# A change to a kernel

A Trainium2 kernel in raw Bass. Each change is traced through the code before it is run; then its result is given, and at the end why.

## The inputs

From the reference program:

~~~python
D_MODEL = 1024
BATCH = 1
SEQ = 512
DEPTH = 1
EPS = 1e-6
CHUNK = 128
SSD_INNER = D_MODEL
SSD_HEADDIM = 64
SSD_HEADS = SSD_INNER // SSD_HEADDIM
SSD_GROUPS = 2
SSD_STATE = 128
SSD_CONV = 4
SSD_CONV_DIM = SSD_INNER + 2 * SSD_GROUPS * SSD_STATE
LRU_WIDTH = D_MODEL
LRU_BLOCKS = 4
LRU_BLOCK = LRU_WIDTH // LRU_BLOCKS
LRU_CONV = 4
LRU_C = 8.0
RET_HEADS = 4
RET_QK_DIM = D_MODEL // (2 * RET_HEADS)
RET_V_DIM = D_MODEL // RET_HEADS
RET_WIDTH = RET_HEADS * RET_V_DIM
ROPE_BASE = 10000.0
FFN_DIM = 3 * D_MODEL
FFN_CONV = 3
N_BRANCHES = 3
IN_SPLITS = (SSD_INNER, SSD_CONV_DIM, SSD_HEADS, LRU_WIDTH, LRU_WIDTH,
             RET_HEADS * RET_QK_DIM, RET_HEADS * RET_QK_DIM, RET_WIDTH, RET_WIDTH,
             N_BRANCHES * D_MODEL)
IN_PROJ_DIM = sum(IN_SPLITS)
DEPTH_2 = 2
N_A_LAYERS = DEPTH_2 // 2
N_B_LAYERS = DEPTH_2 - N_A_LAYERS
D_FF = 2816
FFN_HALF = 0.5
MEM_TOKENS = 256
MEM_HEADS = 4
MEM_HEAD_DIM = 64
MEM_WIDTH = MEM_HEADS * MEM_HEAD_DIM
def setup_inputs(seed=0):
    out = dict(first_inputs(seed))
    for name, value in second_inputs(seed + 1).items():
        if name != "x":
            out[name + "_2"] = value
    return out
def setup_inputs(seed=0):
    import zlib
    import numpy as np
    out = dict(_drawn_inputs(seed))
    spreads = {}
    factors = {'ssd_conv_b': 2.708,
     'ssd_norm': 3.94,
     'lru_b_a': 8.0,
     'lru_b_i': 8.0,
     'norm_ffn': 2.726,
     'ffn_conv_b': 3.8,
     'mem_norm_g_2': 8.0,
     'g_mem_q_2': 8.0,
     'g_mem_k_2': 8.0,
     'g_q_lora_2': 8.0,
     'g_q_nope_2': 8.0,
     'g_q_rope_2': 8.0,
     'kv_norm_g_2': 8.0,
     'g_ckv_2': 8.0,
     'g_k_nope_2': 8.0,
     'g_k_rope_2': 8.0}
    for name, (base, spread) in spreads.items():
        noise = np.random.default_rng([zlib.crc32(name.encode()), seed]).standard_normal(out[name].shape)
        drawn = base * np.exp(spread * noise) if base else spread * noise
        out[name] = __import__('jax').numpy.asarray(drawn.astype(out[name].dtype))
    for name, factor in factors.items():
        out[name] = (out[name] * factor).astype(out[name].dtype)
    return out
~~~

## The kernel

This version passes the check below. Parts that the changes do not touch are left out, as marked.

~~~python
from contextlib import ExitStack
import numpy as np
import concourse.bass as bass
from concourse import mybir
F32 = mybir.dt.float32
F32R = mybir.dt.float32r
I32 = mybir.dt.int32
ALU = mybir.AluOpType
ACT = mybir.ActivationFunctionType
AX = mybir.AxisListType
P = 128
S = 512
D = 1024
DT = D // P
# ... lines 15 to 28 left out
MLA_HEADS, QK_DIM = 6, 192
# ... lines 30 to 78 left out
UQ_PANEL, UQ_TILE = (2, 3, 4, 6, 5), (4, 5, 8, 9, 12, 13, 15, 16, 14)
# ... lines 80 to 82 left out
SMALL_NORMS = [("ckv", 2, 2 * P, S, (0, 1, 2, 3)), ("krope", 1, 64, S, (0, 1, 2, 3)),
# ... lines 84 to 101 left out
VECS = [
# ... lines 103 to 106 left out
    ("g_q_nope_2", 1), ("g_q_rope_2", 1), ("kv_norm_g_2", 8), ("g_ckv_2", 2), ("g_k_nope_2", 1), ("g_k_rope_2", 1),
# ... lines 108 to 111 left out
MATS = ["ident", "ones", "upper", "neg_lower", "half_turn", "ones64"]
# ... lines 113 to 139 left out
    def columns(self, k, side, which, e=None):
# ... lines 141 to 157 left out
def build(nc, A, out):
    with ExitStack() as ctx:
        def sb(stack, name, shape, dt=F32):
            return stack.enter_context(nc.sbuf_tensor(name, shape, dt))
        def sem(name):
            return ctx.enter_context(nc.semaphore(name))
        raw = sb(ctx, "raw", [P, RAW, KB * P])
        w_hi = sb(ctx, "w_hi", [P, HL, KB * P], F32R)
        w_lo = sb(ctx, "w_lo", [P, HL, KB * P], F32R)
        h_hi = sb(ctx, "h_hi", [P, DT, S], F32R)
        h_lo = sb(ctx, "h_lo", [P, DT, S], F32R)
        x = sb(ctx, "x", [P, DT, S])
        stage = sb(ctx, "stage", [P, 2, S])
        tmp = sb(ctx, "tmp", [P, 4, S])
        cpad = sb(ctx, "cpad", [P, 2, S + 4])
        acc = sb(ctx, "acc", [P, S])
        rstd = sb(ctx, "rstd", [P, S])
# ... lines 175 to 181 stand in the diff
                xb = sb(r1, "xb", [P, DT, S])
                xb_hi = sb(r1, "xb_hi", [P, DT, S], F32R)
                xb_lo = sb(r1, "xb_lo", [P, DT, S], F32R)
            with ExitStack() as r1:
                xbc = sb(r1, "xbc", [P, XBC, S])
# ... lines 187 to 223 left out
        with ExitStack() as two:
            ckv = sb(two, "ckv", [P, 2, S])
            krope = sb(two, "krope", [P, 1, S])
# ... lines 227 to 229 left out
            with ExitStack() as m:
# ... lines 231 to 242 left out
                with ExitStack() as a:
# ... lines 244 to 247 left out
                    q_nope = sb(a, "q_nope", [P, MLA_HEADS, S])
                    k_nope = sb(a, "k_nope", [P, MLA_HEADS, S])
                    v_mla = sb(a, "v_mla", [P, CH, MLA_HEADS * P])
                    with ExitStack() as b:
                        mem_x1 = sb(b, "mem_x1", [P, DT, MEM])
                    with ExitStack() as b:
                        q_rope = sb(b, "q_rope", [P, MLA_HEADS // 2, S])
# ... lines 255 to 257 left out
        ps = ctx.enter_context(nc.psum_tensor("ps", [P, 8, S], F32))
# ... lines 259 to 268 left out
        rope2, angle, turns = cpad[:, :, 4:], ckv[:, 0], ckv[:, 1]
# ... lines 270 to 305 left out
        drained = sem("drained")
        posted = sem("posted")
        conv_done = sem("conv_done")
        dve_step = sem("dve_step")
# ... lines 310 to 314 left out
        aux_done = sem("aux_done")
        aux_used = sem("aux_used")
# ... lines 317 to 344 left out
        sin_done = sem("sin_done")
# ... lines 346 to 350 left out
        act_squared = sem("act_squared")
# ... lines 352 to 366 left out
        mem_pairs = PairedHeads(mem_sems, MEM_HEADS // 2, 2, 2 * mem_first.steps, MEM_HEADS // 2, lambda q: MEM, MEM_D ** -0.5,
                                mem_probs, mem_p_tok, 80, lambda t: (h_hi[:, MLA_HEADS + t], h_lo[:, MLA_HEADS + t]))
        mla_pairs = PairedHeads(mla_sems, MLA_HEADS // 2, 1, 0, 0, lambda q: P * (q + 1), QK_DIM ** -0.5,
# ... lines 370 to 374 left out
        def score_bank(at_step, side):
            return SCORES[at_step % 2][side]
# ... lines 377 to 385 left out
        IDENT, ONES = mat["ident"], mat["ones"]
# ... lines 387 to 394 left out
        def vcol(name, c, i=None, step=0):
            return col(vec, VCOL[name] + c, i, step)
# ... lines 397 to 424 left out
        block = ctx.enter_context(nc.Block())
# ... lines 426 to 458 left out
        def _(pool):
# ... lines 460 to 487 left out
            pool.dma_start(krope[:, 0].bitcast(I32), A["positions"].to_broadcast([P, S])).then_inc(side_loaded, 16)
# ... lines 489 to 497 left out
        def _(pe):
# ... lines 499 to 509 left out
            def bank_free(t, i=None, step=0):
                if t >= BANKS:
                    pe.wait_ge(drained, at(t - BANKS + 1, i, step))
# ... lines 513 to 552 left out
            def norm_sum(ready, value, cols=S, tiles=DT):
                pe.wait_ge(ready, value)
                if aux[0]:
                    pe.wait_ge(aux_used, aux[0])
# ... lines 557 to 566 left out
            def aux_tile():
                if aux[0] >= 4:
                    pe.wait_ge(aux_used, aux[0] - 3)
                if norms[0]:
                    pe.wait_ge(rms_done, norms[0])
                aux[0] += 1
                return ps[:, AUX + (aux[0] - 1) % 4]
            sum_at, spread_at = {}, {}
            def sums(*names):
                for name in names:
# ... lines 577 to 585 left out
                    mm.then_inc(aux_done, 1)
                    sum_at[name] = aux[0]
            def spread_norms(*names):
                for name in names:
                    n = NORM[name]
                    pe.wait_ge(aux_used, sum_at[name])
# ... lines 592 to 599 left out
                    mm.then_inc(aux_done, 1)
                    spread_at[name] = aux[0]
            def normalised(name):
                pe.wait_ge(aux_used, spread_at[name])
            def memory_sum(value):
                pe.wait_ge(acc_ready, value)
                nc.tensor.matmul(aux_tile()[:, 0:MEM], ONES, acc[:, 0:MEM], start=True, stop=True).then_inc(aux_done, 1)
            def round_sums(r):
                dst, heads = aux_tile(), len(ROUNDS[r])
                ones = ONES[:, 0:32] if by_head(r) else mat["ones64"][:, 48:80]
                pe.wait_ge(act_squared, DT + heads * r + heads)
                for j in range(heads):
                    mm = nc.tensor.matmul(dst[32 * j:32 * j + 32, :], ones, square_slot[square_of(r, j)], start=True, stop=True)
                mm.then_inc(aux_done, 1)
                sum_at[r] = aux[0]
            def round_spread(r):
                pe.wait_ge(aux_used, sum_at[r])
                dst = [aux_tile() for _ in ROUNDS[r]]
                wide = P if by_head(r) else 64
                for first in range(0, P, wide):
                    for j in range(len(ROUNDS[r])):
# ... lines 621 to 623 left out
                        if first + wide == P:
                            mm.then_inc(aux_done, 1)
# ... lines 626 to 665 left out
            for b in range(LRU_BLOCKS):
# ... lines 667 to 669 left out
                for m in range(4):
                    if b:
                        pe.wait_ge(drained, t + m - 5)
# ... lines 673 to 676 left out
                for j in range(2):
                    pe.wait_ge(lo_of(n + 1 + j), split_count(n + 1 + j))
                    pe.wait_ge(drained, t + j - 7 if b >= 2 else st.t)
# ... lines 680 to 691 left out
            for g in range(SSD_GROUPS):
                dst = aux_tile()
# ... lines 694 to 696 left out
                mm.then_inc(aux_done, 1)
            for g in range(SSD_GROUPS):
                dst = aux_tile()
                for c in range(CH - 1):
                    mm = nc.tensor.transpose(dst[:, P * c:P * c + P], xbc[:, 8 + g, P * c:P * c + P], IDENT)
                mm.then_inc(aux_done, 1)
            br1_tiles(2, 4)
            pe.wait_ge(acs_ready, 1)
            dst = aux_tile()
# ... lines 706 to 708 left out
            mm.then_inc(aux_done, 1)
            turned = aux[0]
            br1_tiles(4, 6)
            pe.wait_ge(aux_used, turned)
            nc.tensor.matmul(aux_tile()[:, 0:64], IDENT[:, P - 1:P].to_broadcast([P, P]), acs_tok, start=True, stop=True)\
                .then_inc(aux_done, 1)
# ... lines 715 to 720 left out
            def xs_turned(first, last):
                for j in range(first, last):
                    dst = aux_tile()
                    for c in range(CH):
                        mm = nc.tensor.transpose(dst[:, P * c:P * c + P], xbc[:, j, P * c:P * c + P], IDENT)
                    mm.then_inc(aux_done, 1)
# ... lines 727 to 773 left out
            pe.wait_ge(aux_used, aux[0])
# ... lines 775 to 816 left out
            pe.wait_ge(aux_used, aux[0])
# ... lines 818 to 867 left out
            def memory_turned(v_in, j, ready):
                pe.wait_ge(*ready)
                dst = aux_tile()
                for c in range(MEM // P):
                    mm = nc.tensor.transpose(dst[:, P * c:P * c + P], v_in[:, j, P * c:P * c + P], IDENT)
                mm.then_inc(aux_done, 1)
# ... lines 874 to 890 left out
            for j in range(2):
                memory_turned(mem_vt, j, (drained, ST["mem0"].t + 3 + j))
            conv_part(ST["conv"], 1)
            round_spread(0)
            def first_scores(k):
                if k:
                    pe.wait_ge(mem_first.exp_done, mem_first.count(k - 1, 1))
                else:
                    pe.wait_ge(aux_used, aux[0])
# ... lines 900 to 932 left out
            for j in range(5):
                tile_part(st.n + j, st.t + j, h_hi, h_lo, 0, 1, KB, ready=new_x("s1a_out") if j == 0 else None)
                if j == 0:
                    late_sum()
                    sums("ckv", "krope")
                if j == 1:
# ... lines 939 to 944 stand in the diff
                pe.wait_ge(lo_of(n), split_count(n))
                pe.wait_ge(lat_ready, 1)
                for m in range(4):
                    bank_free(t + m)
                    for k in range(2):
                        mm = three(bank(t + m), *blocks(n, 2 * m + k), lat_hi[:, k], lat_lo[:, k], k == 0, k == 1)
                mm.then_inc(panel_done, 1)
                if g == 0:
# ... lines 953 to 960 stand in the diff
                    bank_free(t)
                    pe.wait_ge(drained, ST["ukv"].t + 2 * hd + 2)
                    for c in range(CH):
                        mm = nc.tensor.transpose(bank(t)[:, P * c:P * c + P], q_nope[:, hd, P * c:P * c + P], IDENT)
                    mm.then_inc(v_turned, 1)
# ... lines 966 to 968 left out
            def uq_gemm(g):
# ... lines 970 to 972 left out
                for m in range(min(2, 9 - 2 * g)):
                    t = st.t + UQ_TILE[2 * g + m]
# ... lines 975 to 984 left out
            uq_gemm(0)
            v_turned_tiles(2)
            round_spread(2)
            round_sums(3)
# ... lines 989 to 1004 stand in the diff
            def mla_scores(k, dst):
                j, w, q = mla_pairs.pair(k), mla_pairs.width(k), mla_pairs.queries(k)
                for side in range(2):
                    nc.tensor.matmul(dst[side][:, 0:w], q_nope[:, 2 * j + side, q], k_nope[:, 2 * j + side, 0:w],
                                     start=True, stop=False)
                for side in range(2):
                    nc.tensor.matmul(dst[side][:, 0:w], q_rope[side_rows(side), j, q], krope[side_rows(side), 0, 0:w],
# ... lines 1012 to 1015 left out
            def pair_scores(at_step):
                a, k = STEPS[at_step]
                if at_step >= 2:
                    before, kb = STEPS[at_step - 2]
                    pe.wait_ge(before.exp_done, before.count(kb, 1))
                dst = score_bank(at_step, 0), score_bank(at_step, 1)
# ... lines 1022 to 1025 left out
            def pair_turned(at_step):
                a, k = STEPS[at_step]
                for side in range(2):
                    if at_step:
                        before, kb = STEPS[at_step - 1]
# ... lines 1031 to 1045 left out
            def pair_values(at_step):
                a, k = STEPS[at_step]
# ... lines 1048 to 1050 left out
                    mla_values_of(k)
            pe.wait_ge(drained, ST["wo1"].t)
            normalised(3)
            pair_scores(0)
            pair_scores(1)
# ... lines 1056 to 1063 stand in the diff
            for at_step, (a, k) in enumerate(STEPS):
                if at_step == 2:
                    pe.wait_ge(aux_used, last_norms)
                if at_step + 2 < len(STEPS):
                    pair_scores(at_step + 2)
                if at_step:
                    pair_values(at_step - 1)
                pair_turned(at_step)
            gemm("wo1", h_hi, h_lo, (mla_pairs.pv_taken, lambda k: min(k + 1, MLA_HEADS)),
                 more=(mem_pairs.pv_taken, lambda k: mem_pairs.t0 + k - MLA_HEADS + 1 if k >= MLA_HEADS else 0),
# ... lines 1074 to 1076 left out
        def _(act):
# ... lines 1078 to 1086 left out
            def drain(n, t, dst, i=None, step=0, tstep=0, func=ACT.Copy, rows=slice(0, P), cols=S, bias=0.0, scale=1.0, src=None):
                act.wait_ge(panel_done, at(n + 1, i, step))
                src = bank(t) if src is None else src
                nc.scalar.activation(dst, src[rows, 0:cols], func, bias=bias, scale=scale).then_inc(drained, 1)
# ... lines 1091 to 1121 left out
            def round_squares(r, *tiles):
                for j, tile in enumerate(tiles):
                    nc.scalar.activation(square_slot[square_of(r, j)], tile, ACT.Square).then_inc(act_squared, 1)
            def round_root(r):
                aux[0] += 1
                act.wait_ge(aux_done, aux[0])
                nc.scalar.activation(rows_rstd[r % 2], ps[0:96, AUX + (aux[0] - 1) % 4], ACT.Sqrt, bias=eps_col[0:96],
                                     scale=1.0 / (P if by_head(r) else 64)).then_inc(rows_rooted, 1)
            def roots(*names):
                for name in names:
                    n = NORM[name]
                    aux[0] += 1
                    act.wait_ge(aux_done, aux[0])
                    nc.scalar.activation(small[:, n.stats], ps[:, AUX + (aux[0] - 1) % 4, 0:n.stats.stop - n.stats.start],
                                         ACT.Sqrt, bias=eps_col, scale=1.0 / n.dim).then_inc(small_rms, 1)
            def memory_hi(l, mem, hi):
                for k in range(DT):
                    nc.scalar.activation(hi[:, k], mem[:, k], ACT.Copy, scale=vcol("mem_norm_g_2", 8 * l + k))\
                        .then_inc(mem_cast, 1)
            def memory_root():
                aux[0] += 1
                act.wait_ge(aux_done, aux[0])
# ... lines 1144 to 1164 left out
            for k in range(DT):
                act.wait_ge(x_loaded[k // 2], 16)
                nc.scalar.activation(u_hi[:, k], x[:, k], ACT.Copy, scale=vcol("norm_mix", k)).then_inc(u_cast, 1)
# ... lines 1168 to 1170 left out
            for k in range(DT):
                if k == DT // 2:
                    split(2)
                nc.scalar.activation(x_squares[k], x[:, k], ACT.Square).then_inc(act_squared, 1)
# ... lines 1175 to 1177 left out
            nc.scalar.activation(small[0:16, 8:9], vcol("ssd_a_log", 0)[0:16], ACT.Exp).then_inc(sp_exp, 1)
# ... lines 1179 to 1183 left out
            for j in range(DT):
# ... lines 1185 to 1190 left out
                if j == 1:
                    act.wait_ge(drained, st.t)
# ... lines 1193 to 1199 left out
            for b in range(LRU_BLOCKS):
                n, t = st.n + 3 * b, st.t + 6 * b
                split(n + 2)
                for m in range(2):
# ... lines 1204 to 1209 left out
                    act.wait_ge(drained, t + 2 * m + 1)
# ... lines 1211 to 1241 left out
            drain(n, t, decay[0:16, 0], func=ACT.Identity, rows=slice(0, 16), bias=vcol("ssd_dt_bias", 0)[0:16])
# ... lines 1243 to 1253 left out
            act.wait_ge(aux_used, aux[0] - DT)
# ... lines 1255 to 1258 left out
            def pair_out(p):
                dst = stage_slot(st.s + p)
                act.wait_ge(y_done, 2 * p + 2)
                nc.scalar.activation(dst, bank(st.t + (2 + 2 * p if p < DT - 2 else DT + p)), ACT.Copy).then_inc(drained, 1)
# ... lines 1263 to 1290 left out
            act.wait_ge(drained, st.t + st.tiles)
            st = ST["v"]
            def v_drains(half, first, last):
                for c in range(first, last):
# ... lines 1295 to 1298 left out
                    nc.scalar.activation(v_tok[:, c, S * half:S * half + S], bank(st.t + 4 * half + c), ACT.Copy)\
                        .then_inc(drained, 1)
# ... lines 1301 to 1334 left out
            def ret_drains(hd):
# ... lines 1336 to 1338 left out
                for j in range(2):
                    act.wait_ge(ret_done, 2 * hd + j + 1)
                    nc.scalar.activation(ret_out[hd % 2][j], bank(st.t + ret_tile(hd, j)), ACT.Copy).then_inc(drained, 1)
# ... lines 1342 to 1379 left out
            def silus(name, first=None):
                gates(name, ACT.Silu, lambda c, i: act.wait_ge(drained, at(ST[name].t + 2 * c + 1, i, 4)), first)
# ... lines 1382 to 1404 left out
            act.wait_ge(drained, ST["mem0"].t + 2)
# ... lines 1406 to 1422 left out
            nc.scalar.activation(rope2, rope2, ACT.Sin).then_inc(sin_done, 1)
# ... lines 1424 to 1426 left out
            gemm("s1a_out", to_stage("s1a_out"), parts=3)
            for j in range(5):
                split(ST["mla_in"].n + j + 1)
                if j == 0:
                    root()
# ... lines 1432 to 1438 stand in the diff
                if g == 0:
                    act.wait_ge(side_loaded, 80)
                    act.wait_ge(panel_done, st.n)
                    memory_hi(1, mem_x1, mem1_hi)
                    act.wait_ge(drained, st.t)
                if g == 2:
                    act.wait_ge(drained, st.t + 7)
# ... lines 1446 to 1452 left out
            def v_copies(first):
                for hd in range(first, first + 2):
                    act.wait_ge(v_turned, hd + 1)
                    nc.scalar.activation(v_mla[:, :, P * hd:P * hd + P],
                                         bank(st.t + V_TILE[hd]).rearrange("p (c n) -> p c n", n=P), ACT.Copy)\
                        .then_inc(drained, 1)
            def uq_drain(g, first=0):
                for k in range(2 * g + first, min(2 * g + 2, 9)):
                    drain(st.n + UQ_PANEL[g], st.t + UQ_TILE[k], q_rope[:, k - 2] if 2 <= k < 5 else q_nope[:, k if k < 2 else k - 3])
            def mem1_drain(j):
                drain(st.n + MEM1_PANEL[j], st.t + MEM1_TILE[j], mem_k1[:, j] if j < 2 else mem_vt1[:, j - 2], cols=MEM)
            def square_of_round(r, j, tile):
                nc.scalar.activation(square_slot[square_of(r, j)], tile, ACT.Square).then_inc(act_squared, 1)
            def drained_up_to(tile):
                act.wait_ge(drained, st.t + tile + 1)
# ... lines 1468 to 1472 left out
            act.wait_ge(drained, st.t)
# ... lines 1474 to 1477 left out
            split(st.n + 3)
            act.wait_ge(mem_scaled, 2)
            round_squares(3, qm[:, 0], qm[:, 1], mem_k1_whole)
            uq_drain(0)
# ... lines 1482 to 1488 stand in the diff
            v_copies(4)
            drained_up_to(UQ_TILE[3])
            for j in range(2):
                square_of_round(4, j, q_rope[:, j])
            drain(st.n + UQ_PANEL[2], st.t + UQ_TILE[4], q_rope[:, 2])
            split(st.n + 6)
            drained_up_to(UQ_TILE[4])
            square_of_round(4, 2, q_rope[:, 2])
# ... lines 1497 to 1510 stand in the diff
            split(st.n + 9)
            round_root(6)
            mem1_drain(3)
            def pair_copies(at_step):
                for side in range(2):
                    copy_turned(*STEPS[at_step], side, ps[:, TURNED[side]])
            for at_step, (a, k) in enumerate(STEPS):
                for side in range(2):
                    exponentials(a, k, side, score_bank(at_step, side))
                if at_step:
                    pair_copies(at_step - 1)
# ... lines 1522 to 1525 left out
        def _(dve):
# ... lines 1527 to 1529 left out
            def done(ins):
                steps.up(ins)
                dve.wait_ge(dve_step, steps.value())
# ... lines 1533 to 1545 left out
            def drained_tile(t, i=None, step=0):
                dve.wait_ge(drained, at(t + 1, i, step))
# ... lines 1548 to 1581 left out
            def square_sum(src, final, cols=S, scratch=None):
                sq = (tmp[:, 3] if scratch is None else scratch)[:, 0:cols]
                done(v.tensor_tensor(sq, src, src, ALU.mult))
                ins = v.tensor_tensor(acc[:, 0:cols], acc[:, 0:cols], sq, ALU.add)
# ... lines 1586 to 1595 left out
            def scaled(n, t, dst, i=None, step=0, scale=rstd[:]):
                dve.wait_ge(panel_done, at(n + 1, i, step))
                v.tensor_tensor(dst, bank(t), scale, ALU.mult).then_inc(drained, 1)
# ... lines 1599 to 1608 left out
            def convolve(dst, src, taps, weight, bias, c, i, step, final, first):
# ... lines 1610 to 1612 left out
                else:
                    done(v.tensor_scalar(dst, src[:, first:first + S], w[0], bias(c, i, step), ALU.mult, ALU.add))
                for k in range(1, taps):
                    ins = v.scalar_tensor_tensor(out=dst, in0=src[:, first + k:first + k + S], scalar=w[k], in1=dst,
                                                 op0=ALU.mult, op1=ALU.add)
# ... lines 1618 to 1621 left out
            def log1p_twice(n, z, w):
                done(v.tensor_scalar(z, n, 2.0, None, ALU.add))
# ... lines 1624 to 1628 left out
                for k in range(7, 0, -1):
                    done(v.scalar_tensor_tensor(out=n, in0=n, scalar=coef[k], in1=w, op0=ALU.add, op1=ALU.mult))
                done(v.scalar_tensor_tensor(out=n, in0=n, scalar=1.0, in1=z, op0=ALU.add, op1=ALU.mult))
# ... lines 1632 to 1634 left out
            def aux_tile():
                aux[0] += 1
                dve.wait_ge(aux_done, aux[0])
                return ps[:, AUX + (aux[0] - 1) % 4]
# ... lines 1639 to 1642 left out
            def reciprocals(*names):
                for name in names:
# ... lines 1645 to 1647 left out
                    v.reciprocal(small[:, n.stats], small[:, n.stats]).then_inc(aux_used, 1)
            def small_norm(name, tiles, gains):
                r = aux_tile()[:, 0:NORM[name].cols]
                for tile, gain in zip(tiles, gains):
                    ins = v.scalar_tensor_tensor(out=tile, in0=tile, scalar=gain, in1=r, op0=ALU.mult, op1=ALU.mult)
                ins.then_inc(aux_used, 1)
            def small_results():
                dve.wait_ge(aux_used, aux[0])
# ... lines 1656 to 1674 left out
            def round_reciprocal(r):
                aux[0] += 1
                dve.wait_ge(rows_rooted, r + 1)
                v.reciprocal(rows_rstd[r % 2], rows_rstd[r % 2]).then_inc(aux_used, 1)
            def round_norms(gain, *tiles):
                for tile in tiles:
                    v.scalar_tensor_tensor(out=tile, in0=tile, scalar=gain, in1=aux_tile(), op0=ALU.mult, op1=ALU.mult)\
                        .then_inc(aux_used, 1)
            def residual(scale, name, gain, base=None, to=(h_hi, h_lo), old=None):
                st = ST[name]
                def post(c, i):
# ... lines 1686 to 1692 left out
                    ins = v.scalar_tensor_tensor(out=xt, in0=src, scalar=scale, in1=xt if base is None else base[:, c],
                                                 op0=ALU.mult, op1=ALU.add)
# ... lines 1695 to 1707 left out
            for k in range(DT):
                dve.wait_ge(x_loaded[k // 2], 16)
                dve.wait_ge(u_cast, k + 1)
                v.scalar_tensor_tensor(out=u_lo[:, k], in0=x[:, k], scalar=vcol("norm_mix", k), in1=u_hi[:, k].bitcast(F32),
# ... lines 1712 to 1719 left out
            v.tensor_copy(ident_r[:], mat["ident"])
            v.tensor_copy(neg_r[:], mat["neg_lower"]).then_inc(consts_ready, 1)
# ... lines 1722 to 1725 left out
            for k in range(1, DT):
                dve.wait_ge(act_squared, k + 1)
                ins = v.tensor_tensor(x_squares[0], x_squares[0], x_squares[k], ALU.add)
# ... lines 1729 to 1735 left out
            def lru_taps(c):
                src, dst = drained_to[c], xb[:, c]
                w = [vcol("lru_conv_w", 8 * k + c) for k in range(4)]
                done(v.tensor_scalar(dst, src, w[3], vcol("lru_conv_b", c), ALU.mult, ALU.add))
                for back in range(1, 4):
                    later = dst[:, back:]
                    ins = v.scalar_tensor_tensor(out=later, in0=src[:, 0:S - back], scalar=w[3 - back], in1=later,
                                                 op0=ALU.mult, op1=ALU.add)
# ... lines 1744 to 1749 left out
            def mix_tile(k):
                normalise(x, lambda k: vcol("norm_mix", k), h_hi, h_lo, (k,))
            for c in range(DT):
# ... lines 1753 to 1758 left out
                else:
                    dve.wait_ge(drained, st.t + c - 3)
# ... lines 1761 to 1764 left out
            for j in range(5):
                if j < 4:
                    dve.wait_ge(drained, ST["lru_x"].t + 5 + j)
# ... lines 1768 to 1773 left out
            done(v.scalar_tensor_tensor(out=neg, in0=lam, scalar=0.0, in1=neg, op0=ALU.max, op1=ALU.add))
# ... lines 1775 to 1781 left out
            for b in range(LRU_BLOCKS):
                n, t = st.n + 3 * b, st.t + 6 * b
                split(n + 2)
                for m in range(2):
# ... lines 1786 to 1788 left out
                    done(v.scalar_tensor_tensor(out=u, in0=u, scalar=1.0, in1=xb[:, j], op0=ALU.add, op1=ALU.mult))
                    done(v.scalar_tensor_tensor(out=fall[:, j], in0=q, scalar=1.0, in1=tmp[:, m], op0=ALU.add, op1=ALU.mult))
# ... lines 1791 to 1831 left out
            for g in range(SSD_GROUPS):
                src = aux_tile()
                v.tensor_tensor(cb[:, g].rearrange("p (c n) -> p c n", n=P), src.rearrange("p (c n) -> p c n", n=P),
                                mat["upper"].unsqueeze(1).to_broadcast([P, CH, P]), ALU.mult).then_inc(aux_used, 1)
            for g in range(SSD_GROUPS):
                src = aux_tile()
                v.tensor_copy(b_tok[:, g], src[:, 0:(CH - 1) * P].rearrange("p (c n) -> p c n", n=P)).then_inc(aux_used, 1)
            src = aux_tile()
            done(v.tensor_copy(dt_tok, src[:, 0:64]))
            v.tensor_copy(acs_tok, src[:, 64:128]).then_inc(aux_used, 1)
            br1_tiles(3, 6)
            src = aux_tile()
            dve.wait_ge(aux_used, aux[0] - 1)
            done(v.tensor_copy(whole_chunk, src[:, 0:64]))
            v.tensor_tensor(tail, whole_chunk, acs_tok, ALU.subtract).then_inc(aux_used, 1)
            br1_tiles(6, 8)
            st = ST["ssd_y"]
            for j in range(DT):
# ... lines 1850 to 1853 left out
                ins.then_inc(aux_used, 1)
# ... lines 1855 to 1858 left out
            def weigh(g):
                if g == 0:
                    dve.wait_ge(aux_used, aux[0])
# ... lines 1862 to 1866 left out
            def carry(g, c, b):
# ... lines 1868 to 1874 left out
                v.tensor_tensor(states[c][g], states[c][g], ps[:, b], ALU.add).then_inc(state_taken, 1)
            def pair_in(p):
# ... lines 1877 to 1881 left out
                done(v.scalar_tensor_tensor(out=y, in0=y, scalar=vcol("ssd_d", p), in1=stage[:, (st.s + p) % 2],
                                            op0=ALU.mult, op1=ALU.add))
                v.tensor_tensor(y[:, P:S], y[:, P:S], late, ALU.add).then_inc(posted, 1)
# ... lines 1885 to 1909 left out
            def next_branch(name, split_out=False, gate=lambda c, i: pick(sg, c, i, 4)):
                def post(c, i):
                    part, m = tmp[:, 2 + c % 2], pick(x, c, i, 4)
                    done(v.tensor_tensor(part, gate(c, i), stage[:, (ST[name].s + c) % 2], ALU.mult))
                    ins = v.tensor_tensor(m, m, part, ALU.add)
# ... lines 1915 to 1922 left out
            normalise(xbc, lambda k: vcol("ssd_norm", k), br_hi, br_lo)
            dve.wait_ge(gate0_ready, 2)
            gemm("br0", next_branch("br0"), 1)
            def rope_first(i):
                a, b, dst = rope_in[2 * i % 4], rope_in[2 * i % 4 + 1], 4 * (i % 2) + 2 * (i // 2)
                dve.wait_ge(drained, ST["qk"].t + 2 * i + 2)
# ... lines 1929 to 1933 left out
            def rope_last(i):
# ... lines 1935 to 1937 left out
                for e in range(2):
                    rows = slice(64 * e, 64 * e + 64)
                    ins = v.tensor_tensor(qk[64:P, dst + e], a[rows], b[rows], ALU.add)
# ... lines 1941 to 1995 left out
            x_gemm("wo", residual(1.0, "wo", lambda c, i: vcol("norm_ffn", c, i, 4), x_in), 3, groups=(0, 1))
# ... lines 1997 to 2021 left out
            def f1_conv(n, t, c, g, i):
# ... lines 2023 to 2025 left out
                convolve(g, cpad[:, cv % 2], 3, lambda k, c, i, s: vcol("ffn_conv_w", F1 * k + c, i, s),
                         lambda c, i, s: vcol("ffn_conv_b", c, i, s), c, i, 2, conv_done, 2)
            repeat(dve, "f1_in", 4, two_halves("f1_in", f1_conv, lambda c, i: (pick(mid1_hi, c, i, 2), pick(mid1_lo, c, i, 2)),
                                              reciprocal_root), (steps, 8), True)
            def gain2(l, which):
                return lambda k, i=None: vcol("norm_g_2", 8 * (3 * l + which) + k, i, 4)
            def unnormed(c, i):
                xt, z, final, gain = pick(x, c, i, 4), tmp[:, 2], vcol("norm_final", c, i, 4), gain2(0, 0)(c, i)
                done(v.tensor_tensor(xt, xt, stage[:, (ST["f1_out"].s + c) % 2], ALU.add))
# ... lines 2035 to 2038 left out
                v.tensor_tensor(spare[:, 0], spare[:, 0], z, ALU.add).then_inc(tile_squared, 1)
# ... lines 2040 to 2042 left out
            def two_roots():
                both = spare[:, 1]
                dve.wait_ge(ss_done, norms[0] + 2)
                done(v.tensor_scalar(both, ps[:, AUX], EPS / D, EPS * EPS, ALU.mult, ALU.add))
                v.scalar_tensor_tensor(out=both, in0=ps[:, AUX + 1], scalar=1.0 / D, in1=both, op0=ALU.mult, op1=ALU.add)\
# ... lines 2048 to 2053 left out
            def last_normed(c, i):
                xt = pick(x, c, i, 4)
                done(v.scalar_tensor_tensor(out=xt, in0=xt, scalar=vcol("norm_final", c, i, 4), in1=rstd[:],
# ... lines 2057 to 2069 left out
            def memory_sum():
                dve.wait_ge(mem_squared, 1)
                v.tensor_reduce(acc[:, 0:MEM], mem_squares.rearrange("p k n -> p n k"), AX.X, ALU.add).then_inc(acc_ready, 1)
            def memory_rms():
                aux[0] += 1
                dve.wait_ge(mem_rms, 1)
                v.reciprocal(mem_root, mem_root).then_inc(aux_used, 1)
                dve.wait_ge(aux_used, aux[0])
            def memory_lo(l, mem, hi, lo, tiles):
                for k in tiles:
                    dve.wait_ge(mem_cast, 8 * l + k + 1)
                    v.scalar_tensor_tensor(out=lo[:, k], in0=mem[:, k], scalar=vcol("mem_norm_g_2", 8 * l + k),
                                           in1=hi[:, k].bitcast(F32), op0=ALU.mult, op1=ALU.subtract).then_inc(h_ready, 1)
            def memory_drain(j):
# ... lines 2084 to 2086 left out
                v.tensor_tensor(dst, bank(st.t + j)[:, 0:MEM], mem_root, ALU.mult).then_inc(drained, 1)
            def memory_scaled(j):
                dve.wait_ge(drained, ST["uq"].t + MEM1_TILE[j] + 1)
                tile = mem_k1[:, j] if j < 2 else mem_vt1[:, j - 2]
                v.tensor_tensor(tile, tile, mem_root, ALU.mult).then_inc(mem_scaled, 1)
            def memory_values(v_by_token, j):
                src = aux_tile()
                v.tensor_copy(v_by_token[:, :, P * j:P * j + P],
                              src[:, 0:MEM].rearrange("p (c n) -> p c n", n=P)).then_inc(aux_used, 1)
            def memory_gain(which, l):
                return [vcol(f"g_mem_{which}_2", l)]
            ffn("s0a", gain2(0, 1), two_roots, spare[:, 1], last_root, old=last_normed)
            gc, conv = tmp[:, 0], tmp[:, 1]
            def conv_part(st, j, part, head):
# ... lines 2101 to 2108 left out
                if part == 1:
                    done(v.tensor_tensor(cpad[:, j % 2, 4:], gc, stage[:, 0], ALU.mult))
                    convolve(conv, cpad[:, j % 2], 3, lambda k, c, i, s: vcol("conv_w_2", CONV_T * k + c, i, s), None,
# ... lines 2112 to 2141 left out
            round_norms(*memory_gain("q", 0), qm[:, 0], qm[:, 1])
            round_norms(*memory_gain("k", 0), mem_k_whole)
# ... lines 2144 to 2153 left out
            attended(mem_first, 1, FIRST_OUT)
            clear_acc()
            x_gemm("wo0", residual(1.0, "wo0", gain2(0, 2)), 3)
            magic = 1.5 * 2.0 ** 23
            c1 = 6.28125
# ... lines 2159 to 2164 stand in the diff
            def rotary_turns(quarter):
                done(v.tensor_scalar(turns, angle, 1.0 / (2 * np.pi), quarter, ALU.mult, ALU.add))
                done(v.tensor_scalar(turns, turns, magic, magic, ALU.add, ALU.subtract))
            def rotary_rest(part, quarter):
                done(v.scalar_tensor_tensor(out=part, in0=turns, scalar=-c1, in1=angle, op0=ALU.mult, op1=ALU.add))
                done(v.scalar_tensor_tensor(out=part, in0=turns, scalar=-c2, in1=part, op0=ALU.mult, op1=ALU.add))
                done(v.scalar_tensor_tensor(out=part, in0=turns, scalar=-c3, in1=part, op0=ALU.mult, op1=ALU.add))
                done(v.tensor_scalar(part, part, quarter * 2 * np.pi, 3.1415925, ALU.add, ALU.min))
                v.tensor_scalar(part, part, -3.1415925, None, ALU.max).then_inc(sin_in, 1)
            def rotary_tables(c, part):
# ... lines 2175 to 2177 left out
                if (c, part) == (1, 1):
                    rotary_rest(rope2[:, 0], 0.25)
                if (c, part) == (2, 0):
                    rotary_turns(0.0)
                if (c, part) == (2, 1):
                    rotary_rest(rope2[:, 1], 0.0)
            ffn("s0b", gain2(1, 0), during=rotary_tables)
            def kv_input(c):
                for k in range(2 * c, 2 * c + 2):
                    times_gain(h2_hi[:, k], h2_lo[:, k], x[:, k], vcol("kv_norm_g_2", k), h_ready)
            swiglu("s1a_in0", reciprocal_root, behind=kv_input)
            for j in range(3):
                split(ST["ckv"].n + j + 1)
                scaled(ST["ckv"].n + j, ST["ckv"].t + j, ckv[:, j] if j < 2 else krope[:, 0])
# ... lines 2192 to 2196 left out
            squares("krope", krope[:, 0])
# ... lines 2198 to 2200 left out
            reciprocals("ckv", "krope")
            scaled(st.n + 1, st.t + 1, cq[:, 1])
            split(st.n + 3)
            small_norm("ckv", [ckv[:, 0], ckv[:, 1]], [vcol("g_ckv_2", 0), vcol("g_ckv_2", 1)])
            small_norm("krope", [krope[:, 0]], [vcol("g_k_rope_2", 0)])
            small_results()
            for k in range(2):
                halves(lat_hi[:, k], lat_lo[:, k], ckv[:, k], lat_ready if k else None)
            scaled(st.n + 2, st.t + 2, cq[:, 2])
            split(st.n + 4)
            drained_tile(st.t + 2)
            squares("cq", *(cq[:, k] for k in range(3)))
# ... lines 2213 to 2218 stand in the diff
            memory_lo(1, mem_x1, mem1_hi, mem1_lo, range(0, 4))
            small_norm("cq", [cq[:, k] for k in range(3)], [vcol("g_q_lora_2", k) for k in range(3)])
# ... lines 2221 to 2230 stand in the diff
            split(ST["uq"].n + 1)
            round_reciprocal(1)
            round_norms(gk, *(k_nope[:, hd] for hd in range(3)))
            for j in range(2):
                memory_scaled(j)
            round_reciprocal(2)
            round_norms(gk, *(k_nope[:, hd] for hd in range(3, 6)))
# ... lines 2238 to 2250 stand in the diff
            def pair_max(at_step, side):
                maxima(*STEPS[at_step], side, score_bank(at_step, side))
            def pair_outs(at_step):
                a, k = STEPS[at_step]
# ... lines 2255 to 2259 left out
            round_norms(gq, *(q_nope[:, hd] for hd in range(3, 6)))
            for j in range(2):
                memory_values(mem_v1, j)
            for at_step in range(len(STEPS)):
                for side in range(2):
# ... lines 2265 to 2272 stand in the diff
            clear_acc()
            x_gemm("wo1", residual(1.0, "wo1", gain2(1, 2), to=(h2_hi, h2_lo)), 3, groups=(0, 1))
            ffn("s1b", None, cut=H2 // 2)
def panels_of(w, ktiles=KB):
    k, n = w.shape
# ... lines 2278 to 2290 left out
def weight_stream(I):
# ... lines 2292 to 2316 left out
    uq = I["w_uq_2"].reshape(-1, MLA_HEADS, QK_DIM)
    uq = np.concatenate([uq[:, :2, :P].reshape(-1, 2 * P), uq[:, :, P:].reshape(-1, MLA_HEADS * 64),
                         uq[:, 2:, :P].reshape(-1, (MLA_HEADS - 2) * P)], 1)
# ... lines 2320 to 2357 left out
def kernel(**inputs):
    from concourse import bacc
    from concourse.bass_utils import run_bass_kernel_spmd
    I = {k: np.asarray(a) for k, a in inputs.items()}
# ... lines 2362 to 2365 left out
        I[name] = np.concatenate([I[name].reshape(-1), np.zeros(P - SSD_HEADS, np.float32)])
    for name in ("g_mem_q_2", "g_mem_k_2", "g_q_rope_2", "g_k_rope_2"):
        I[name] = np.repeat(I[name].reshape(-1, 1, 64), 2, 1)
# ... lines 2369 to 2381 left out
~~~

## The check

Each version is built for the chip and then run in the instruction-level simulator with its race detector on. The run must end, and the outputs must be finite and agree with the reference within bounds. A version can fail by a data race, a semaphore race, a deadlock, NaN or inf, wrong values, a read of memory that it has not written, or a refusal by the build. The simulator fills memory that was never written with NaN and refuses most reads of bytes that still belong to an earlier tile. The race detector takes semaphore waits and drains, with what follows from them, as order. Queue order serves between TensorE's matmuls and transposes, except in the row-tile case below; on another engine it does not order a compute instruction's write after an earlier compute instruction's read, whatever the distance. It also counts as data races, when nothing orders them, two engines on one PSUM bank and 32-partition quadrant, reads included; two matmuls from different row tiles of one tiling mode into one bank and quadrant; and two Pool instructions in which different Q7 cores both read or both write the same 16 partitions, the cores being counted from each operand's start partition. A wait on an engine's compute instruction covers its earlier compute instructions. Most reads of SBUF or PSUM bytes last written under another tensor's name are refused, padding included.

## Change 1, to the kernel above

~~~diff
--- before.py
+++ after.py
@@ -175,7 +175,8 @@
         vec = sb(ctx, "vec", [P, NVEC])
         mats = sb(ctx, "mats", [P, len(MATS), P])
         neg_r = sb(ctx, "neg_r", [P, P], F32R)
-        sb(ctx, "fill", [P, 2 * P + 8])
+        half_gain = sb(ctx, "half_gain", [P, P])
+        sb(ctx, "fill", [P, P + 8])
         mat = {name: mats[:, j] for j, name in enumerate(MATS)}
         with ExitStack() as one:
             with ExitStack() as r1:
@@ -939,6 +940,8 @@
                     spread_norms("ckv", "krope")
                 if j == 3:
                     sums("cq")
+                    normalised("krope")
+                    nc.tensor.matmul(aux_tile(), mat["half_turn"], krope[:, 0], start=True, stop=True).then_inc(aux_done, 1)
             st = ST["ukv"]
             for g in range(3):
                 n, t = st.n + g, st.t + 4 * g
@@ -953,8 +956,10 @@
                     spread_norms("cq")
             round_sums(1)
             st = ST["uq"]
-            def turn(tile):
-                nc.tensor.matmul(aux_tile(), mat["half_turn"], tile, start=True, stop=True).then_inc(aux_done, 1)
+            def turn(j):
+                k = j + 2
+                pe.wait_ge(drained, st.t + UQ_TILE[k] + 1)
+                nc.tensor.matmul(aux_tile(), half_gain[:], q_rope[:, j], start=True, stop=True).then_inc(aux_done, 1)
             def v_turned_tiles(first):
                 for hd in range(first, first + 2):
                     t = st.t + V_TILE[hd]
@@ -989,16 +994,16 @@
             uq_gemm(1)
             v_turned_tiles(4)
             round_spread(3)
-            turn(krope[:, 0])
+            for j in range(2):
+                turn(j)
             uq_gemm(2)
             uq_gemm(4)
             round_sums(4)
+            turn(2)
             uq_gemm(3)
             round_spread(4)
             round_sums(5)
             mem1_gemm(2)
-            normalised(4)
-            turn(q_rope[:, 0])
             round_spread(5)
             round_sums(6)
             mem1_gemm(3)
@@ -1056,8 +1061,6 @@
             round_spread(6)
             for j in range(2):
                 memory_turned(mem_vt1, j, (mem_scaled, 3 + j))
-            for j in range(1, MLA_HEADS // 2):
-                turn(q_rope[:, j])
             last_norms = aux[0]
             assert (last_norms - 4) % 4 == TURNED[0] - AUX
             pe.wait_ge(aux_used, last_norms - 2)
@@ -1432,7 +1435,7 @@
                     roots("ckv", "krope")
                     aux[0] += 2
             roots("cq")
-            aux[0] += 1
+            aux[0] += 2
             st = ST["ukv"]
             for g in range(3):
                 split(st.n + g + 1)
@@ -1482,7 +1485,7 @@
             split(st.n + 4)
             v_copies(2)
             round_root(3)
-            aux[0] += 4
+            aux[0] += 5
             act.wait_ge(h_ready, 5 * DT)
             uq_drain(1)
             split(st.n + 5)
@@ -1497,14 +1500,14 @@
             uq_drain(2, 1)
             uq_drain(4)
             round_root(4)
-            aux[0] += 3
+            aux[0] += 4
             split(st.n + 7)
             drained_up_to(UQ_TILE[5])
             round_squares(5, *(q_nope[:, hd] for hd in range(3)))
             uq_drain(3)
             split(st.n + 8)
             round_root(5)
-            aux[0] += 4
+            aux[0] += 3
             drained_up_to(UQ_TILE[7])
             round_squares(6, *(q_nope[:, hd] for hd in range(3, 6)))
             mem1_drain(2)
@@ -2159,6 +2162,7 @@
             c2 = float(np.float32(np.round((2 * np.pi - c1) * 2.0 ** 20) / 2.0 ** 20))
             c3 = 2 * np.pi - c1 - c2
             def rotary_angle():
+                done(v.tensor_scalar(half_gain[:], mat["half_turn"], vcol("g_q_rope_2", 0), None, ALU.mult))
                 dve.wait_ge(side_loaded, 64)
                 done(v.tensor_copy(angle, krope[:, 0].bitcast(I32)))
                 done(v.tensor_scalar(angle, angle, vcol("inv_freq", 0), None, ALU.mult))
@@ -2213,6 +2217,11 @@
             scaled(st.n + 3, st.t + 3, qm[:, 0])
             split(st.n + 5)
             reciprocals("cq")
+            turned = aux_tile()
+            dve.wait_ge(sin_done, 1)
+            done(v.tensor_tensor(turned, turned, rope2[:, 1], ALU.mult))
+            done(v.tensor_tensor(krope[:, 0], krope[:, 0], rope2[:, 0], ALU.mult))
+            v.tensor_tensor(krope[:, 0], krope[:, 0], turned, ALU.add).then_inc(aux_used, 1)
             scaled(st.n + 4, st.t + 4, qm[:, 1])
             split(ST["ukv"].n + 1)
             dve.wait_ge(panel_done, st.n + 5)
@@ -2221,10 +2230,12 @@
             small_results()
             for k in range(3):
                 halves(cq_hi[:, k], cq_lo[:, k], cq[:, k], lat_ready if k == 2 else None)
-            def turn(tile):
+            def turn(j):
+                tile = q_rope[:, j]
                 turned = aux_tile()
+                dve.wait_ge(act_squared, DT + 3 * 4 + j + 1)
                 done(v.tensor_tensor(turned, turned, rope2[:, 1], ALU.mult))
-                done(v.tensor_tensor(tile, tile, rope2[:, 0], ALU.mult))
+                done(v.scalar_tensor_tensor(out=tile, in0=tile, scalar=gr, in1=rope2[:, 0], op0=ALU.mult, op1=ALU.mult))
                 v.tensor_tensor(tile, tile, turned, ALU.add).then_inc(aux_used, 1)
             gk, gq, gr = vcol("g_k_nope_2", 0), vcol("g_q_nope_2", 0), vcol("g_q_rope_2", 0)
             memory_lo(1, mem_x1, mem1_hi, mem1_lo, range(4, 8))
@@ -2238,13 +2249,15 @@
             round_reciprocal(3)
             round_norms(*memory_gain("q", 1), qm[:, 0], qm[:, 1])
             round_norms(*memory_gain("k", 1), mem_k1_whole)
-            dve.wait_ge(sin_done, 1)
-            turn(krope[:, 0])
+            turn(0)
             split(ST["uq"].n + 6)
+            turn(1)
             round_reciprocal(4)
-            round_norms(gr, *(q_rope[:, j] for j in range(3)))
+            turn(2)
+            small_results()
+            for j in range(3):
+                v.tensor_tensor(q_rope[:, j], q_rope[:, j], aux_tile(), ALU.mult).then_inc(aux_used, 1)
             round_reciprocal(5)
-            turn(q_rope[:, 0])
             round_norms(gq, *(q_nope[:, hd] for hd in range(3)))
             memory_scaled(2)
             round_reciprocal(6)
@@ -2265,8 +2278,6 @@
                     probabilities(*STEPS[at_step], side)
                     if at_step + 1 < len(STEPS):
                         pair_max(at_step + 1, side)
-                if at_step < 2:
-                    turn(q_rope[:, at_step + 1])
                 if at_step >= 2:
                     pair_outs(at_step - 2)
             pair_outs(len(STEPS) - 1)
~~~

### Trace

1. Hunks in order.
 - Allocation: `half_gain` [P, P] is added and `fill` goes from 2P+8 to P+8 columns.
 - PE, `mla_in` j == 3: waits for `normalised("krope")`, then a `half_turn` matmul on `krope` into an aux tile.
 - PE `turn(j)`: waits on `drained`, uses `half_gain` and `q_rope[:, j]`.
 - PE order: turns 0 and 1 after `round_spread(3)`, turn 2 after `round_sums(4)`; the old turns go, also those after `memory_turned`.
 - ACT: `aux[0]` constants 1→2, 4→5, 3→4, 4→3.
 - DVE: `half_gain` is filled in `rotary_angle`; the krope rotation moves after `reciprocals("cq")`; `turn(j)` waits on `act_squared` and applies `gr`; the round 4 norm becomes a plain multiply after the turns; turns leave the step loop.

2. Space. Before: `[P, 2 * P + 8]` fp32 is 1056 bytes per partition. After: 512 + 544 = 1056. Later addresses need no growth. `fill` is never read.

3. Is `half_gain` written before its first read, and legal? DVE does `done(v.tensor_scalar(half_gain[:], mat["half_turn"], vcol("g_q_rope_2", 0), None, ALU.mult))`, the same form as the `inv_freq` multiply two lines on. It precedes the sine inputs, hence all of `mla_in`. PE's first read is turn 0, after waits on aux tiles that DVE released much later, and such a wait covers earlier DVE work. The operands are fp32, as in the old turn. The host's `np.repeat(..., 2, 1)` gives `g_q_rope_2` 128 rows, so the column is whole.

4. Aux numbering around krope. PE issues: ckv sum a, krope sum b, ckv spread c, krope spread d, cq sum e, krope turn f, cq spread g. ACT: `roots("ckv", "krope")` takes a and b, `aux[0] += 2` skips c and d, `roots("cq")` takes e, and the new `aux[0] += 2` skips f and g. DVE: reciprocals a, b; small_norm c, d; `reciprocals("cq")` e; `turned = aux_tile()` f; `small_norm("cq")` g. The three agree, and f releases `aux_used` once.

5. Can the wait in j == 3 form a cycle? `normalised("krope")` needs DVE's `small_norm("krope")`. That follows `scaled(st.n + 1, ...)`, which needs panel 1, and the spreads, which PE issues at j == 1. Neither needs tile 4. DVE then waits for f before `scaled(st.n + 4, ...)`; PE issues f before tile 4 and f reuses the bank of b, already released. No cycle.

6. The krope data. The matmul reads `krope` after its norm; DVE overwrites it only after `aux_tile()` has waited for that matmul. `dve.wait_ge(sin_done, 1)` names a sine that ACT runs before the `s1a_out` gemm. The two products are each closed by `done` before the add. The scores read `krope` long after later `aux_used` waits.

7. Aux numbering for rounds 3 to 6, relative to sum 3 = 1. PE: spread 3 = 2, 3, 4; turn 0 = 5; turn 1 = 6; sum 4 = 7; turn 2 = 8; spread 4 = 9, 10, 11; sum 5 = 12; spread 5 = 13, 14, 15; sum 6 = 16. ACT: from 1, +5 then +1 gives 7; +4 then +1 gives 12; +3 then +1 gives 16. DVE: reciprocal 1, norms 2 to 4, turns 5 and 6, reciprocal 7, turn 8, multiplies 9 to 11, reciprocal 12. All agree.

8. Does turn(j) on PE read finished data? k = j + 2 gives UQ_TILE 8, 9, 12. `uq_drain` sends k = 2, 3, 4 to `q_rope[:, 0..2]`, so waits of `st.t` + 9, 10, 13 name those drains. Tiles 8 and 9 come from `uq_gemm(1)`, issued before the turns, and drained in `uq_drain(1)`. Tile 12 follows `v_copies(4)` on ACT, and `uq_gemm(2)` stands before turn 2. No drain that a turn waits for there waits for that turn itself.

9. Can DVE overwrite `q_rope` while ACT squares it? The wait is `DT + 3 * 4 + j + 1`. `round_sums` uses `DT + heads * r + heads`; round 3 has three tiles and round 4 the three q_rope tiles, so with three per round the square of tile j is number DT + 12 + j + 1. The count fits. It also covers the drain, earlier on ACT. The PE matmul's read is covered by `aux_tile()`.

10. Cycles through slot reuse and splits. Tile 5 needs 1 released, 6 needs 2, 7 needs 3, 8 needs 4: DVE's round 3 work, all before turn 0. Tiles 9, 10, 11 need 5, 6, 7, and 12 needs 8; DVE reaches 8 without waiting for anything past 8. `split(ST["uq"].n + 6)` now follows DVE's turn 0, which waits for ACT's square 0 after tiles 8 and 9. Panel 6 belongs to `uq_gemm(3)` (UQ_PANEL[3] = 6), which PE reaches after turn 2. `round_reciprocal(4)` needs ACT's root after `uq_drain(4)`; that gemm and sum 4 precede turn 2 on PE, and its panel is 5. No cycle in the printed lines; what `split` itself waits on is left out.

11. Values. The stationary operand is used transposed, so output m sums H[k, m]·g[k]·q[k]: the turn of g·q. DVE adds q·g·cos, and multiplies last by the reciprocal root. Spread 4 covers 64 rows at a time, one head, and a rotation stays in its head, so the factor commutes. The squares come from raw q, as RMS norm needs. `small_results()` waits through tile 8 before the multiplies, so the turns' last adds have landed. One PSUM input per instruction, and `gr` is bound before turn is called.

12. Do the moved tail tiles break the waits there? After `round_spread(6)` (17, 18, 19) come the memory turns 20 and 21, so `last_norms` is 21, the same total as before since four turns remain. The assert therefore keeps its value. TURNED[0] and the next slot belong to 18 and 19, which `last_norms - 2` releases. Those releases also cover every q_rope norm. Tiles 20 and 21 are released in `memory_values`, which previously was inside that wait and now is not.

13. Would `mem_v1` then be ready even for a read in `pair_values(0)`, which is called before the at_step 2 wait? DVE runs both `memory_values` before the step loop's `probabilities`. `pair_turned(0)` on PE transposes those probabilities before `pair_values(0)`; its wait line is left out, but it must wait on them, and a wait on DVE covers its earlier instructions. The same order frees the banks of 20 and 21 earlier than the old turns 1 and 2 did.

14. Weighing. No fault is found. The riskiest new access is DVE's in-place write of `q_rope` before its norm, against ACT's squares and PE's turn; `dve.wait_ge(act_squared, DT + 3 * 4 + j + 1)` with `aux_tile()` closes it. The remaining risk is the left-out waits in `split` and `pair_turned`. The forecast is a pass.

Verdict before the run: it passes the check (chance of passing: 86 in 100).

### Result

The version passed the check.

## Why change 1 passed

A near version failed with a data race:

~~~text
RaceCondition: Single-core race (core 0)
READ(q_rope) without proper synchronization with prior op WRITE(q_rope) which is DVE instruction #1965, but this READ is only synchronized with DVE instructions through #1964.
Prior Instruction I-16955 : DVE TensorTensor wait:S[dve_step]>=834 out=[dt.float32@q_rope_set+1024:[[1536, 128], [1, 512]]] in=[dt.float32@q_rope_set+1024:[[1536, 128], [1, 512]], dt.float32@ps_set+3584:[[4096, 128], [1, 512]]] op=AluOpType.add  update:S[aux_used]++1
[cut]
~~~

From that version to this one:

~~~diff
--- before.py
+++ after.py
@@ -2255,4 +2255,5 @@
             round_reciprocal(4)
             turn(2)
+            small_results()
             for j in range(3):
                 v.tensor_tensor(q_rope[:, j], q_rope[:, j], aux_tile(), ALU.mult).then_inc(aux_used, 1)
~~~

The tightest new place is DVE's own read-after-write on `q_rope[:, 2]`. The add that ends `turn(2)` carries `.then_inc(aux_used, 1)`, not `done`, and the multiply loop that follows reads and rewrites the same tile. `aux_tile()` waits only on `aux_done`, which PE raises after spread matmuls that do not depend on that add. Only `small_results()`, through `dve.wait_ge(aux_used, aux[0])`, makes DVE wait for it.

The near version lacks just that line. Its message names a `q_rope` read against an add into `q_rope_set+1024`, which is j = 2 at 512 columns per tile, with `update:S[aux_used]++1`. That add is #1965. The read is ordered only through #1964, which fits the last `done` inside `turn(2)`. Tiles 0 and 1 were safe even there, because the later `done` waits cover the earlier adds.

The deciding rule comes from the message and from the Trainium skill's VectorE page: program order on that engine does not make a read after a write safe, and a semaphore does. The kernel before the change ran the norms first and each turn later, so no norm read a turn's fresh add.

The other new hazards close too: `act_squared` covers ACT's squares, and PE, ACT and DVE count the same aux tiles.

On a chip. No chip run of this version is shown, and a pass in the simulator leaves that open.

The trace in hindsight. Step 11 decided it: "`small_results()` waits through tile 8 before the multiplies, so the turns' last adds have landed". The near run shows that this line is needed. Step 14 ranked the wait on ACT's squares as the riskiest access instead; that wait is also needed by the code, but its removal was not run.

Details of steps 8 and 3 are wrong, without effect on the verdict. Step 8 has `uq_drain` send k = 4 to `q_rope[:, 2]`, but the call is `uq_drain(2, 1)`, which starts at k = 5, and the direct `drain(st.n + UQ_PANEL[2], st.t + UQ_TILE[4], q_rope[:, 2])` drains that tile; the wait of `st.t` + 13 still names it. Step 3 puts the `inv_freq` multiply two lines on, and it is three. The counts hold: DVE's 1, 5, 6, 8, 9 to 11 and 12, ACT's 7, 12 and 16, and `last_norms` at 21 in the same numbering.

Step 10 left open what `split` waits on, and step 13 assumed a wait in `pair_turned` that is left out. The pass settles both for the simulator only.

To carry over. When a change swaps the order of two in-place VectorE operations on one tile, check that an explicit drain stands between them or that the second waits for a semaphore raised by the first operation's last write or by a later compute instruction of that engine, or for one that another engine raises after such a wait of its own; a wait on another engine's independent result does not order them.
